# A change to a kernel

A Trainium2 kernel in Tile for eight cores. Each change is traced through the code before it is run; then its result is given, and at the end why.

## The inputs

From the reference program:

~~~python
D_MODEL = 1024
BATCH = 1
SEQ = 512
DEPTH = 1
CHUNK = 64
Q_BLOCK = 128
D_FF = 2816
EPS = 1e-6
GLA_HEADS = 4
GLA_DK = 48
GLA_DV = 96
GLA_RANK = 16
GLA_GATE_NORM = 16.0
DIFF_HEADS = 4
DIFF_DQK = 48
DIFF_DV = 96
CONV_DIM = 256
CONV_WIDTH = 3
NUM_BUCKETS = 32
MAX_DISTANCE = 128
GLA_WIDTH = GLA_HEADS * GLA_DV
DIFF_WIDTH = DIFF_HEADS * DIFF_DV
MIX_WIDTH = GLA_WIDTH + DIFF_WIDTH + CONV_DIM
IN_SPLITS = (GLA_HEADS * GLA_DK, GLA_HEADS * GLA_DK, GLA_WIDTH, GLA_RANK, GLA_WIDTH,
             DIFF_HEADS * 2 * DIFF_DQK, DIFF_HEADS * 2 * DIFF_DQK, DIFF_WIDTH,
             CONV_DIM, CONV_DIM, CONV_DIM)
N_IN = 3088
kernel_name = "hybrid_gla_diffattn_shortconv_macaron"
_drawn_inputs = setup_float32
def setup_float32(seed: int = 0) -> dict:
    key = jax.random.key(0)
    ks = jax.random.split(key, 32)
    f32 = jnp.float32
    def nrm(i, shape, scale):
        return jax.random.normal(ks[i], shape, f32) * scale
    def gain(i, shape):
        return 1.0 + 0.02 * jax.random.normal(ks[i], shape, f32)
    L = DEPTH
    return {
        "x": nrm(0, (BATCH, SEQ, D_MODEL), 1.0),
        "ffn1_norm": gain(1, (L, D_MODEL)),
        "ffn1_gate": nrm(2, (L, D_MODEL, D_FF), D_MODEL ** -0.5),
        "ffn1_up": nrm(3, (L, D_MODEL, D_FF), D_MODEL ** -0.5),
        "ffn1_down": nrm(4, (L, D_FF, D_MODEL), D_FF ** -0.5),
        "mix_norm": gain(5, (L, D_MODEL)),
        "w_in": nrm(6, (L, D_MODEL, N_IN), D_MODEL ** -0.5),
        "gla_gk_up": nrm(7, (L, GLA_RANK, GLA_HEADS * GLA_DK), GLA_RANK ** -0.5),
        "gla_gk_bias": nrm(8, (L, GLA_HEADS * GLA_DK), 0.1),
        "gla_norm": gain(9, (L, GLA_DV)),
        "diff_lambda_q1": nrm(10, (L, DIFF_DQK), 0.1),
        "diff_lambda_k1": nrm(11, (L, DIFF_DQK), 0.1),
        "diff_lambda_q2": nrm(12, (L, DIFF_DQK), 0.1),
        "diff_lambda_k2": nrm(13, (L, DIFF_DQK), 0.1),
        "diff_subln": gain(14, (L, DIFF_DV)),
        "rel_bias": nrm(15, (NUM_BUCKETS, DIFF_HEADS), 0.5),
        "conv_w": nrm(16, (L, CONV_WIDTH, CONV_DIM), CONV_WIDTH ** -0.5),
        "w_out": nrm(17, (L, MIX_WIDTH, D_MODEL), MIX_WIDTH ** -0.5),
        "ffn2_norm": gain(18, (L, D_MODEL)),
        "ffn2_gate": nrm(19, (L, D_MODEL, D_FF), D_MODEL ** -0.5),
        "ffn2_up": nrm(20, (L, D_MODEL, D_FF), D_MODEL ** -0.5),
        "ffn2_down": nrm(21, (L, D_FF, D_MODEL), D_FF ** -0.5),
        "final_norm": gain(22, (D_MODEL,)),
    }
def setup_float32(seed=0):
    import zlib
    import numpy as np
    out = dict(_drawn_inputs(seed))
    spreads = {}
    factors = {'ffn1_norm': 4.591,
     'gla_gk_bias': 4.232,
     'gla_norm': 8.0,
     'diff_subln': 7.666,
     'ffn2_norm': 8.0,
     'final_norm': 2.822}
    for name, (base, spread) in spreads.items():
        noise = np.random.default_rng([zlib.crc32(name.encode()), seed]).standard_normal(out[name].shape)
        drawn = base * np.exp(spread * noise) if base else spread * noise
        out[name] = __import__('jax').numpy.asarray(drawn.astype(out[name].dtype))
    for name, factor in factors.items():
        out[name] = (out[name] * factor).astype(out[name].dtype)
    return out
def setup_inputs():
    return {k: jnp.asarray(v).astype(jnp.bfloat16) for k, v in setup_float32(0).items()}
~~~

## The kernel

This version passes the check below.

~~~python
from concourse import mybir
import concourse.bass as bass
from concourse.masks import make_identity
ALU = mybir.AluOpType
AF = mybir.ActivationFunctionType
BF = mybir.dt.bfloat16
F32 = mybir.dt.float32
AX = mybir.AxisListType
EPS = 1e-6
LAM_INIT = 0.8 - 0.6
FF = 352
MT = [(0, 128), (128, 128), (256, 96)]
DK = 48
SEGS = [(-511, -91, 15), (-90, -64, 14), (-63, -46, 13), (-45, -32, 12), (-31, -23, 11),
        (-22, -16, 10), (-15, -12, 9), (-11, -8, 8), (-7, -7, 7), (-6, -6, 6), (-5, -5, 5),
        (-4, -4, 4), (-3, -3, 3), (-2, -2, 2), (-1, -1, 1), (0, 0, 0), (1, 1, 17), (2, 2, 18),
        (3, 3, 19), (4, 4, 20), (5, 5, 21), (6, 6, 22), (7, 7, 23), (8, 11, 24), (12, 15, 25),
        (16, 22, 26), (23, 31, 27), (32, 45, 28), (46, 63, 29), (64, 90, 30), (91, 128, 31)]
GROUPS = [list(range(8))]
O_GQ, O_GK, O_GV, O_LR, O_GG, O_DQ, O_DK, O_DV, O_CB, O_CC, O_CH = (
    0, 192, 384, 768, 784, 1168, 1552, 1936, 2320, 2576, 2832)
def input_shard_spec():
    s = ("core_a", "core_b", "hbm")
    return {
        "ffn1_gate": (None, None, s), "ffn1_up": (None, None, s), "ffn1_down": (None, s, None),
        "ffn2_gate": (None, None, s), "ffn2_up": (None, None, s), "ffn2_down": (None, s, None),
    }
def kt(g):
    return 2 * (g % 4) + g // 4
def kernel(tc, ins, outs):
    nc = tc.nc
    pid = nc.sync.partition_id()
    hd = pid % 4
    sd = pid // 4
    out = outs[0]
    from contextlib import ExitStack
    with ExitStack() as es:
        P = es.enter_context(tc.sbuf_pool(name="persist", bufs=1))
        W = es.enter_context(tc.sbuf_pool(name="work", bufs=2))
        pA = es.enter_context(tc.psum_pool(name="pA", bufs=3))
        pY = es.enter_context(tc.psum_pool(name="pY", bufs=2))
        pS = es.enter_context(tc.psum_pool(name="pS", bufs=3))
        DR = es.enter_context(tc.tile_pool(name="dr", bufs=1, space=bass.MemoryType.DRAM))
        ld = nc.sync.dma_start
        ident = P.tile([128, 128], BF, name="ident")
        make_identity(nc, ident[:])
        epst = P.tile([128, 1], F32, name="epst")
        nc.vector.memset(epst[:], EPS)
        nc.scalar.preload_act_table_set("natural_log_exp_and_others")
        xb = []
        for i in range(4):
            xb.append(P.tile([128, 1024], BF, name=f"xb{i}"))
        for i in range(2):
            ld(out=xb[i][:], in_=ins["x"][0, i * 128:(i + 1) * 128, :])
        gl = P.tile([24, 128], BF, name="gl")
        def ldg(n, nm):
            ld(out=gl[8 * n:8 * n + 8, :], in_=ins[nm][0].rearrange("(k p) -> k p", p=128))
        ldg(0, "ffn1_norm")
        def load_gu(n, step, engs):
            wg = P.tile([128, 8, FF], BF, name=f"wg{n}")
            wu = P.tile([128, 8, FF], BF, name=f"wu{n}")
            for a in range(0, 8, step):
                for c, (w, nm) in enumerate(((wg, f"ffn{n}_gate"), (wu, f"ffn{n}_up"))):
                    src = ins[nm][0].rearrange("(k p) f -> p k f", p=128)
                    engs[c].dma_start(out=w[:, a:a + step], in_=src[:, a:a + step])
            return wg, wu
        def load_d(n):
            wd = P.tile([128, 3, 1024], BF, name=f"wd{n}")
            d = ins[f"ffn{n}_down"][0]
            ld(out=wd[:, 0:2, :], in_=d[0:256, :].rearrange("(k p) f -> p k f", p=128))
            ld(out=wd[0:96, 2, :], in_=d[256:352, :])
            return (wd,)
        W1 = load_gu(1, 4, (nc.sync, nc.sync))
        ldg(1, "mix_norm")
        ldg(2, "ffn2_norm")
        for i in range(2, 4):
            ld(out=xb[i][:], in_=ins["x"][0, i * 128:(i + 1) * 128, :])
        W1 = W1 + load_d(1)
        xr = P.tile([128, 2, 256], BF, name="xr")
        xv = ins["x"][0].rearrange("(h r) d -> r h d", h=2)
        for j in range(4):
            ld(out=xr[32 * j:32 * j + 32], in_=xv[bass.ds(pid * 32, 32), :, j * 256:j * 256 + 256])
        xres = [xr[:, hf, :] for hf in range(2)]
        wi = P.tile([128, 8, 528], BF, name="wi")
        nc.vector.memset(wi[:, :, 48:64], 0.0)
        nc.vector.memset(wi[:, :, 176:192], 0.0)
        win = ins["w_in"]
        def ldw(dst0, off, n):
            ld(out=wi[:, :, dst0:dst0 + n],
               in_=win[0, :, bass.ds(off, n)].rearrange("(k p) f -> p k f", p=128))
        tab = P.tile([1, 32], BF, name="tab")
        ld(out=tab[:], in_=ins["rel_bias"][:, bass.ds(hd, 1)].rearrange("a b -> b a"))
        ldw(256, pid * 32 + O_CB, 32)
        ldw(288, pid * 32 + O_CC, 32)
        ldw(320, pid * 32 + O_CH, 32)
        ld(out=wi[:, :, 352:368], in_=win[0, :, O_LR:O_LR + 16].rearrange("(k p) f -> p k f", p=128))
        gup = P.tile([128, 48], BF, name="gup")
        ld(out=gup[96:112, :], in_=ins["gla_gk_up"][0, :, bass.ds(hd * 48, 48)])
        gbb = P.tile([48, 1], BF, name="gbb")
        ld(out=gbb[:], in_=ins["gla_gk_bias"][0, bass.ds(hd * 48, 48)].unsqueeze(1))
        ldw(128, hd * 96 + sd * 48 + O_DQ, 48)
        ldw(192, hd * 96 + sd * 48 + O_DK, 48)
        ldw(0, hd * 48 + O_GQ, 48)
        ldw(64, hd * 48 + O_GK, 48)
        ldw(384, hd * 96 + sd * 48 + O_GV, 48)
        ldw(432, hd * 96 + O_DV, 96)
        cwb = P.tile([96, 3], BF, name="cwb")
        ld(out=cwb[64:96, :], in_=ins["conv_w"][0, :, bass.ds(pid * 32, 32)].rearrange("w c -> c w"))
        lmv = P.tile([1, 4, 48], BF, name="lmv")
        for i, nm in enumerate(("diff_lambda_q1", "diff_lambda_q2", "diff_lambda_k1", "diff_lambda_k2")):
            ld(out=lmv[:, i, :], in_=ins[nm][0:1, :])
        tps = pS.tile([128, 24], BF, name="gtp", tag="s")
        nc.tensor.transpose(tps[:], gl[:], ident[0:24, 0:24])
        gT = P.tile([128, 3, 8], F32, name="gT")
        nc.vector.tensor_copy(gT[:].rearrange("p n k -> p (n k)"), tps[:])
        def rsqrt_(dst, src, scale, n=128):
            nc.scalar.activation(dst, src, AF.Ln, bias=epst[0:n, :], scale=scale)
            nc.scalar.activation(dst, dst, AF.Exp, scale=-0.5)
        def sigm(e, gc):
            nc.scalar.activation(e, gc, AF.Exp, scale=-1.0)
            nc.scalar.activation(e, e, AF.Ln, bias=1.0)
            nc.scalar.activation(e, e, AF.Exp, scale=-1.0)
        xT = []
        for hf in range(2):
            xT.append(P.tile([128, 8, 256], BF, name=f"xT{hf}"))
        def prep(hf):
            ss = W.tile([128, 2], F32, name="ss")
            for c in range(2):
                i = 2 * hf + c
                sq = W.tile([128, 1024], BF, name="sq")
                if c == 0 or hf == 1:
                    nc.scalar.activation(sq[:], xb[i][:], AF.Square, accum_out=ss[:, c:c + 1])
                else:
                    nc.vector.scalar_tensor_tensor(sq[:], xb[i][:], 1.0, xb[i][:], ALU.mult, ALU.mult,
                                                   accum_out=ss[:, c:c + 1])
            r = W.tile([128, 2], F32, name="r0")
            rsqrt_(r[:], ss[:], 1.0 / 1024)
            dg = W.tile([128, 2, 128], BF, name="dg0")
            for c in range(2):
                nc.vector.tensor_scalar(dg[:, c, :], ident[:], r[:, c:c + 1], None, ALU.mult)
            for q in range(4):
                ps = pY.tile([128, 2, 256], F32, name="xps", tag="y")
                for k in range(2):
                    kk = 2 * q + k
                    for c in range(2):
                        nc.tensor.matmul(ps[:, k, c * 128:c * 128 + 128],
                                         xb[2 * hf + c][:, kk * 128:kk * 128 + 128],
                                         dg[:, c, :], start=True, stop=True)
                for k in range(2):
                    kk = 2 * q + k
                    if k == 0:
                        last = nc.scalar.mul(xT[hf][:, kk, :], ps[:, k, :], gT[:, 0, kk:kk + 1])
                    else:
                        nc.vector.tensor_scalar(xT[hf][:, kk, :], ps[:, k, :], gT[:, 0, kk:kk + 1], None, ALU.mult)
            return last
        lastA = prep(0)
        def ffn(n, hf, rhs, wts, kout=False):
            wg, wu, wd = wts
            h = P.tile([128, 3, 256], BF, name=f"h{n}{hf}", tag=f"h{hf}")
            def mm(gu, m, c, k, first, last):
                o, sz = MT[m]
                nc.tensor.matmul(gu[0:sz, c, :].rearrange("p (b s q) -> p b s q", b=2, s=8),
                                 (wg, wu)[c][:, k, o:o + sz], rhs(k), start=first, stop=last)
            def act(gu, m):
                o, sz = MT[m]
                gc = W.tile([128, 256], F32, name="gc")
                e = W.tile([128, 256], F32, name="sg")
                nc.vector.tensor_scalar(gc[0:sz, :], gu[0:sz, 0, :], -80.0, None, ALU.max)
                sigm(e[0:sz, :], gc[0:sz, :])
                nc.vector.scalar_tensor_tensor(gc[0:sz, :], gc[0:sz, :], 0.5, gu[0:sz, 1, :], ALU.mult, ALU.mult)
                nc.vector.tensor_tensor(h[0:sz, m, :], gc[0:sz, :], e[0:sz, :], ALU.mult)
            if kout:
                gus = [pA.tile([128, 2, 256], F32, name="gu", tag="gu") for m in range(3)]
                for k in range(4):
                    for c in range(2):
                        for m in range(3):
                            mm(gus[m], m, c, k, k + c == 0, False)
                for m in range(3):
                    for c in range(2):
                        for k in range(4, 8):
                            mm(gus[m], m, c, k, False, k + c == 8)
                    act(gus[m], m)
            else:
                for m in range(3):
                    gu = pA.tile([128, 2, 256], F32, name="gu", tag="gu")
                    for c in range(2):
                        for g in range(8):
                            mm(gu, m, c, kt(g), g == 0, g == 7)
                    act(gu, m)
            ysb = P.tile([128, 4, 2, 256], BF, name=f"ysb{n}{hf}", tag=f"ysb{hf}")
            for b in range(2):
                for ch in range(2):
                    y = pY.tile([128, 512], F32, name="y", tag="y")
                    for m, (o, sz) in enumerate(MT):
                        nc.tensor.matmul(y[:], h[0:sz, m, b * 128:b * 128 + 128],
                                         wd[0:sz, m, ch * 512:ch * 512 + 512], start=m == 0, stop=m == 2)
                    dst = ysb[:, 2 * ch:2 * ch + 2, b, :]
                    src = y[:].rearrange("p (j t) -> p j t", j=2)
                    if ch == 0:
                        nc.scalar.copy(dst, src)
                    else:
                        nc.vector.tensor_copy(dst, src)
            yo = P.tile([128, 256], BF, name=f"yo{n}{hf}")
            src = ysb[:].rearrange("p j b t -> p (j b) t")
            with tc.collective(replica_groups=GROUPS, shared_outs=[yo[:]], shared_ins=[ysb[:]],
                               sems=1, stream=f"s{hf}") as cc:
                (recv,) = cc.sems
                inc = cc.remote_dma_broadcast_einops(
                    yo[:], src, remote_sem=recv, reduce="R (S p) g t -> S (g p) t", op=ALU.add,
                    sizes={"p": 16})
                cc.wait_inc(recv, inc, acquire=[yo[:]], acquire_for_writing=[ysb[:]])
            return yo
        def stats(x, nm):
            sq = W.tile([128, 256], BF, name="sqs")
            ss = W.tile([128, 1], F32, name="sss")
            nc.vector.scalar_tensor_tensor(sq[:], x[:], 1.0, x[:], ALU.mult, ALU.mult, accum_out=ss[:])
            ps = pS.tile([128, 1], F32, name="stp", tag="s")
            nc.tensor.matmul(ps[:], blk[:].rearrange("p a b -> p (a b)"), ss[:], start=True, stop=True)
            r = W.tile([128, 1], F32, name="rs")
            rsqrt_(r[:], ps[:], 1.0)
            return r
        def norm_T(x, gi, nm):
            r = stats(x, nm)
            xn = W.tile([128, 256], BF, name="xn")
            nc.vector.tensor_scalar(xn[:], x[:], r[:], None, ALU.mult)
            ps = pS.tile([128, 2, 128], BF, name="ntp", tag="s")
            for hh in range(2):
                nc.tensor.transpose(ps[:, hh, :], xn[:, hh * 128:hh * 128 + 128], ident[:])
            msg = P.tile([128, 8, 32], BF, name="msg" + nm)
            for hh in range(2):
                nc.vector.tensor_tensor(
                    msg[:, 4 * hh:4 * hh + 4, :], ps[:, hh, :].rearrange("p (j r) -> p j r", j=4),
                    gT[:, gi, :].rearrange("p (j h) -> p h j", h=2)[:, hh, :].unsqueeze(2)
                    .broadcast_to([128, 4, 32]), ALU.mult)
            return msg
        def gather(msg, nm, hf):
            xg = P.tile([128, 8, 8, 32], BF, name="xg" + nm)
            with tc.collective(replica_groups=GROUPS, shared_outs=[xg[:]], sems=1,
                               stream=f"s{hf}") as cc:
                (recv,) = cc.sems
                inc = cc.remote_dma_broadcast_einops(xg[:], msg[:], remote_sem=recv,
                                                     repeat="R p g f -> S p g R f")
                cc.wait_inc(recv, inc, acquire=[xg[:]])
            return xg
        def rhs_nat(t):
            return lambda k: t[:, k, :].rearrange("p (s b q) -> p b s q", b=2, q=16)
        def rhs_xg(t):
            return lambda k: t[:, (k % 2) * 4 + k // 2, :, :].rearrange("p s (b q) -> p b s q", b=2)
        S = P.tile([48, 48], F32, name="S")
        nc.vector.memset(S[:], 0.0)
        kc = P.tile([48, 512], BF, name="kc")
        zb = P.tile([96, 514], F32, name="zb")
        nc.vector.memset(zb[64:96, 0:2], 0.0)
        mx = []
        for hf in range(2):
            mx.append(P.tile([96, 8, 2, 32], BF, name=f"mx{hf}"))
            nc.vector.memset(mx[hf][32:64, :, 1, :], 0.0)
        vs = []
        for hf in range(2):
            vs.append(P.tile([128, 2, 144], BF, name=f"vs{hf}"))
        def gate(msg, hf):
            ps = pS.tile([128, 96], F32, name="gps", tag="s")
            for g in range(8):
                for h in range(4):
                    nc.tensor.matmul(ps[32 * h:32 * h + 32, :], msg[:, g, :],
                                     wgt[:, kt(g), 96 * h:96 * h + 96], start=g == 0, stop=g == 7,
                                     tile_position=(0, 32 * h))
            gc = W.tile([128, 96], F32, name="gcg")
            nc.vector.tensor_scalar(gc[:], ps[:], -80.0, None, ALU.max)
            e = W.tile([128, 96], F32, name="ge")
            sigm(e[:], gc[:])
            nc.vector.tensor_tensor(gc[:], gc[:], gnb[:], ALU.mult)
            gg = W.tile([128, 96], BF, name="gg")
            nc.vector.tensor_tensor(gg[:], e[:], gc[:], ALU.mult)
            pt = pS.tile([48, 2, 128], BF, name="gtp2", tag="s")
            for s in range(2):
                nc.tensor.transpose(pt[:, s, :], gg[:, 48 * s:48 * s + 48], ident[:])
            gt = P.tile([48, 8, 32], BF, name=f"gt{hf}")
            nc.vector.tensor_copy(gt[:].rearrange("p (s h) r -> p s (h r)", s=2), pt[:])
            return gt
        def mixer(hf, xg):
            X = [xg[:, (k % 2) * 4 + k // 2, :, :].rearrange("p s r -> p (s r)") for k in range(8)]
            def proj(c0, m, nm):
                ps = pA.tile([128, 256], F32, name=nm, tag="gu")
                for g in range(8):
                    nc.tensor.matmul(ps[0:m, :], wi[:, kt(g), c0:c0 + m], X[kt(g)],
                                     start=g == 0, stop=g == 7)
                return ps
            m = mx[hf]
            p3 = proj(256, 112, "p3")
            lr = W.tile([112, 256], BF, name="lr")
            nc.scalar.copy(lr[96:112, :], p3[96:112, :])
            cv = W.tile([96, 2, 256], F32, name="cv")
            nc.scalar.copy(cv[64:96, 0, :], p3[0:32, :])
            nc.scalar.copy(cv[64:96, 1, :], p3[32:64, :])
            z0 = 2 + hf * 256
            nc.vector.tensor_tensor(zb[64:96, z0:z0 + 256], p3[64:96, :], cv[64:96, 1, :], ALU.mult)
            zp = pS.tile([48, 256], F32, name="zp", tag="s")
            nc.tensor.matmul(zp[:], gup[96:112, :], lr[96:112, :], start=True, stop=True)
            m1 = W.tile([48, 256], F32, name="m1")
            nc.vector.tensor_scalar(m1[:], zp[:], gb[:], 0.0, ALU.add, ALU.min)
            e = W.tile([48, 256], F32, name="e")
            nc.scalar.activation(e[:], zp[:], AF.Abs, bias=gb[:])
            nc.scalar.activation(e[:], e[:], AF.Exp, scale=-1.0)
            nc.scalar.activation(e[:], e[:], AF.Ln, bias=1.0)
            nc.vector.tensor_tensor(m1[:], m1[:], e[:], ALU.subtract)
            bc = W.tile([48, 256], F32, name="bc")
            nc.vector.tensor_tensor_scan(bc[:], rmask[:], m1[:], 0.0, ALU.mult, ALU.add)
            bc4 = bc[:].rearrange("p (c t) -> p c t", c=4)
            d = W.tile([48, 256], F32, name="d")
            nc.vector.tensor_tensor(d[:].rearrange("p (c t) -> p c t", c=4), bc4,
                                    bc4[:, :, 31:32].broadcast_to([48, 4, 64]), ALU.subtract)
            nc.vector.tensor_scalar(d[:], d[:], -640.0, 640.0, ALU.max, ALU.min)
            eq = W.tile([48, 256], F32, name="eq")
            nc.scalar.activation(eq[:], d[:], AF.Exp, scale=1.0 / 16)
            ek = W.tile([112, 256], F32, name="ek")
            nc.scalar.activation(ek[64:112, :], d[:], AF.Exp, scale=-1.0 / 16)
            ev = W.tile([48, 4, 2], F32, name="ev")
            nc.scalar.activation(ev[:], bc[:].rearrange("p (c a t) -> p c a t", c=4, a=2)[:, :, :, 31],
                                 AF.Exp, scale=1.0 / 16)
            p1 = proj(0, 112, "p1")
            qt = W.tile([48, 256], BF, name="qt")
            nc.vector.scalar_tensor_tensor(qt[:], p1[0:48, :], DK ** -0.5, eq[:], ALU.mult, ALU.mult)
            ktl = W.tile([48, 256], BF, name="ktl")
            nc.vector.tensor_tensor(ktl[:], p1[64:112, :], ek[64:112, :], ALU.mult)
            v = vs[hf]
            for b in range(2):
                pv = pS.tile([128, 144], F32, name="pv", tag="s")
                for g in range(8):
                    k = kt(g)
                    nc.tensor.matmul(pv[:], X[k][:, b * 128:b * 128 + 128], wi[:, k, 384:528],
                                     start=g == 0, stop=g == 7)
                nc.scalar.copy(v[:, b, :], pv[:])
            p2 = proj(128, 112, "p2")
            dq = W.tile([48, 256], BF, name="dq")
            nc.scalar.mul(dq[:], p2[0:48, :], DK ** -0.5)
            nc.vector.tensor_copy(kc[:, hf * 256:hf * 256 + 256], p2[64:112, :])
            tp = pS.tile([128, 2, 48], BF, name="tp", tag="s")
            sp = pS.tile([128, 2, 128], F32, name="sp", tag="s")
            for b in range(2):
                nc.tensor.transpose(tp[:, b, :], ktl[:, b * 128:b * 128 + 128], ident[0:48, 0:48])
                nc.tensor.matmul(sp[:, b, :], ktl[:, b * 128:b * 128 + 128], qt[:, b * 128:b * 128 + 128],
                                 start=True, stop=True)
            kr = W.tile([128, 2, 48], BF, name="kr")
            nc.vector.tensor_copy(kr[:], tp[:])
            sm = W.tile([128, 2, 128], BF, name="sm")
            nc.vector.tensor_tensor(sm[:], sp[:], gmask[:].unsqueeze(1).broadcast_to([128, 2, 128]), ALU.mult)
            kvs = W.tile([48, 4, 48], F32, name="kvs")
            elr = eq[:].rearrange("p (c t) -> p c t", c=4)[:, :, 63:64]
            for b in range(2):
                kv = [pS.tile([48, 48], F32, name=f"kv{a}", tag="s") for a in range(2)]
                for a in range(2):
                    nc.tensor.matmul(kv[a][:], kr[64 * a:64 * a + 64, b, :], v[64 * a:64 * a + 64, b, 0:48],
                                     start=True, stop=True)
                    nc.vector.tensor_scalar(kvs[:, 2 * b + a, :], kv[a][:], elr[:, 2 * b + a, :], None, ALU.mult)
            sr = W.tile([48, 4, 48], BF, name="sr")
            for c in range(4):
                nc.vector.tensor_scalar(sr[:, c, :], S[:], ev[:, c, 0:1], None, ALU.mult)
                nc.vector.scalar_tensor_tensor(S[:], S[:], ev[:, c, 1:2], kvs[:, c, :], ALU.mult, ALU.add)
            op = pS.tile([48, 256], F32, name="op", tag="s")
            for b in range(2):
                nc.tensor.matmul(op[:, b * 128:b * 128 + 128], v[:, b, 0:48], sm[:, b, :],
                                 start=True, stop=False)
                for c in range(2):
                    o = b * 128 + c * 64
                    nc.tensor.matmul(op[:, o:o + 64], sr[:, 2 * b + c, :], qt[:, o:o + 64],
                                     start=False, stop=c == 1)
            nc.vector.tensor_copy(m[0:48, :, 1, :], op[:].rearrange("p (s r) -> p s r", s=8))
            y = W.tile([96, 256], F32, name="cy")
            nc.vector.tensor_scalar(y[64:96, :], zb[64:96, z0 - 2:z0 + 254], cw[64:96, 0:1], None, ALU.mult)
            nc.vector.scalar_tensor_tensor(y[64:96, :], zb[64:96, z0 - 1:z0 + 255], cw[64:96, 1:2], y[64:96, :],
                                           ALU.mult, ALU.add)
            nc.vector.scalar_tensor_tensor(y[64:96, :], zb[64:96, z0:z0 + 256], cw[64:96, 2:3], y[64:96, :],
                                           ALU.mult, ALU.add)
            nc.vector.tensor_tensor(m[64:96, :, 1, :], y[64:96, :].rearrange("p (s r) -> p s r", s=8),
                                    cv[64:96, 0, :].rearrange("p (s r) -> p s r", s=8), ALU.mult)
            for b in range(2):
                i = 2 * hf + b
                nk = 128 * (i + 1)
                ps = pY.tile([128, 512], F32, name="sc", tag="y")
                nc.tensor.matmul(ps[:, 0:nk], dq[:, b * 128:b * 128 + 128], kc[:, 0:nk], start=True, stop=False)
                nc.tensor.matmul(ps[:, 0:nk], jrev[:], BT[:, 512 - nk:512], start=False, stop=True)
                nm = W.tile([128, 1], F32, name="nm")
                nc.vector.tensor_reduce(nm[:], ps[:, 0:nk], AX.X, ALU.max, negate=True)
                pr = W.tile([128, 512], BF, name="pr")
                l = W.tile([128, 1], F32, name="l")
                nc.scalar.activation(pr[:, 0:nk], ps[:, 0:nk], AF.Exp, bias=nm[:], accum_out=l[:])
                nc.vector.reciprocal(l[:], l[:])
                dg = W.tile([128, 128], BF, name="dg")
                nc.vector.tensor_scalar(dg[:], ident[:], l[:], sgn[:], ALU.mult, ALU.mult)
                pt = pY.tile([128, 4, 128], F32, name="pt", tag="y")
                for kb in range(i + 1):
                    nc.tensor.matmul(pt[:, kb, :], pr[:, kb * 128:kb * 128 + 128], dg[:], start=True, stop=True)
                pts = W.tile([128, 4, 128], BF, name="pts")
                if b == 0:
                    nc.scalar.copy(pts[:, 0:i + 1, :], pt[:, 0:i + 1, :])
                else:
                    nc.vector.tensor_copy(pts[:, 0:i + 1, :], pt[:, 0:i + 1, :])
                ot = pS.tile([96, 128], F32, name="ot", tag="s")
                for kb in range(i + 1):
                    nc.tensor.matmul(ot[:], vs[kb // 2][:, kb % 2, 48:144], pts[:, kb, :],
                                     start=kb == 0, stop=kb == i)
                nc.vector.tensor_copy(m[:, 4 * b:4 * b + 4, 0, :], ot[:].rearrange("p (s r) -> p s r", s=4))
            rc = P.tile([96, 8, 2, 32], BF, name=f"rc{hf}")
            with tc.collective(replica_groups=GROUPS, shared_outs=[rc[:]], sems=1, stream=f"s{hf}") as cc:
                (recv,) = cc.sems
                inc = cc.remote_dma_broadcast_einops(
                    rc[:].rearrange("p r a b -> p r (a b)"), m[:].rearrange("p r a b -> p r (a b)"),
                    remote_sem=recv, rearrange="R p S f -> S p R f")
                cc.wait_inc(recv, inc, acquire=[rc[:]])
            return rc
        def owner(hf, rc, gt, x1):
            od = W.tile([96, 4, 32], F32, name="od")
            nc.vector.tensor_tensor(od[:], rc[:, 0:4, 0, :], rc[:, 4:8, 0, :], ALU.add)
            sq = W.tile([96, 4, 32], BF, name="osq")
            nc.scalar.activation(sq[:], od[:], AF.Square)
            sg = W.tile([48, 8, 32], BF, name="osg")
            nc.scalar.activation(sg[:], rc[0:48, :, 1, :], AF.Square)
            ps = pS.tile([96, 2, 128], F32, name="ops", tag="s")
            nc.tensor.matmul(ps[:, 0, :], onest[0:96, 0:96], sq[:].rearrange("p h r -> p (h r)"),
                             start=True, stop=True)
            for s in range(2):
                nc.tensor.matmul(ps[:, 1, :], onest[0:48, 0:96],
                                 sg[:, 4 * s:4 * s + 4, :].rearrange("p h r -> p (h r)"),
                                 start=s == 0, stop=s == 1)
            r = W.tile([96, 2, 128], F32, name="or")
            rsqrt_(r[:], ps[:], 1.0 / 96, 96)
            md = W.tile([96, 4, 32], BF, name="md")
            nc.vector.scalar_tensor_tensor(md[:].rearrange("p h r -> p (h r)"),
                                           od[:].rearrange("p h r -> p (h r)"), sln[:], r[:, 0, :],
                                           ALU.mult, ALU.mult)
            og = W.tile([48, 8, 32], F32, name="og")
            nc.vector.tensor_tensor(og[:], rc[0:48, :, 1, :], gt[:], ALU.mult)
            mg = W.tile([96, 8, 32], BF, name="mg")
            nc.vector.tensor_copy(mg[:], rc[:, :, 1, :])
            for s in range(2):
                nc.vector.tensor_tensor(mg[0:48, 4 * s:4 * s + 4, :], og[:, 4 * s:4 * s + 4, :],
                                        r[0:48, 1, :].rearrange("p (h r) -> p h r", h=4), ALU.mult)
            yp = pS.tile([128, 256], F32, name="yp", tag="s")
            lst = [(md[:, h, :], wod[:, h, :]) for h in range(4)] + \
                  [(mg[:, R, :], wog[:, R, :]) for R in range(8)]
            for n, (a, w) in enumerate(lst):
                for j in range(4):
                    nc.tensor.matmul(yp[32 * j:32 * j + 32, :], a, w[:, j * 256:j * 256 + 256],
                                     start=n == 0, stop=n == len(lst) - 1, tile_position=(0, 32 * j))
            x2 = P.tile([128, 256], F32, name=f"x2{hf}")
            nc.vector.tensor_tensor(x2[:], x1[:], yp[:], ALU.add)
            return x2
        def resid(x, y, nm):
            t = P.tile([128, 256], F32, name=nm)
            nc.vector.tensor_tensor(t[:], x, y[:], ALU.add)
            return t
        def final(hf, x2, yo):
            x3 = resid(x2[:], yo, f"x3{hf}")
            r = stats(x3, "f")
            o = P.tile([128, 256], BF, name=f"fo{hf}")
            nc.vector.scalar_tensor_tensor(o[:], x3[:], r[:], gf[:], ALU.mult, ALU.mult)
            fin = P.tile([128, 8, 256], BF, name=f"fin{hf}")
            with tc.collective(replica_groups=GROUPS, shared_outs=[fin[:]], sems=1, stream=f"s{hf}") as cc:
                (recv,) = cc.sems
                inc = cc.remote_dma_broadcast_einops(fin[:], o[:], remote_sem=recv, repeat="R p f -> S p R f")
                cc.wait_inc(recv, inc, acquire=[fin[:]])
            for j in range(4):
                eng = nc.sync if j % 2 == 0 else nc.scalar
                eng.dma_start(out=out[0, hf * 256:hf * 256 + 256, j * 256:j * 256 + 256]
                              .rearrange("(R q) t -> q R t", R=8), in_=fin[32 * j:32 * j + 32])
        x1, x2, xg, gt, rc, xg2, yo = ([None] * 2 for _ in range(7))
        yo[0] = ffn(1, 0, rhs_nat(xT[0]), W1, kout=True)
        with tc.issue_after(lastA.ins):
            prep(1)
        yo[1] = ffn(1, 1, rhs_nat(xT[1]), W1)
        jrev = P.tile([128, 128], BF, name="jrev")
        nc.gpsimd.memset(jrev[:], 0.0)
        nc.gpsimd.affine_select(out=jrev[:], in_=jrev[:], compare_op=ALU.not_equal, fill=1.0,
                                base=-127, pattern=[[1, 128]], channel_multiplier=1)
        gmask = P.tile([128, 128], BF, name="gmask")
        nc.gpsimd.memset(gmask[:], 1.0)
        nc.gpsimd.affine_select(out=gmask[:], in_=gmask[:], compare_op=ALU.is_ge, fill=0.0,
                                base=0, pattern=[[1, 128]], channel_multiplier=-1)
        nc.gpsimd.memset(gmask[0:64, 64:128], 0.0)
        rmask = P.tile([48, 256], F32, name="rmask")
        nc.vector.memset(rmask[:], 1.0)
        nc.vector.memset(rmask[:].rearrange("p (c t) -> p c t", c=4)[:, :, 0:1], 0.0)
        onest = P.tile([128, 128], BF, name="onest")
        nc.vector.memset(onest[:], 1.0)
        i32 = P.tile([128, 32], F32, name="i32")
        nc.vector.tensor_reduce(i32[:], ident[:].rearrange("p (j r) -> p r j", j=4), AX.X, ALU.add)
        blk = P.tile([128, 4, 32], F32, name="blk")
        nc.vector.tensor_scalar(blk[:], i32[:].unsqueeze(1).broadcast_to([128, 4, 32]),
                                1.0 / 1024, None, ALU.mult)
        wgt = P.tile([128, 8, 384], BF, name="wgt")
        ld(out=wgt[:], in_=win[0, :, O_GG:O_GG + 384].rearrange("(k p) f -> p k f", p=128))
        gnb = P.tile([128, 96], BF, name="gnb")
        ld(out=gnb[:], in_=ins["gla_norm"][0].partition_broadcast(128))
        slb = P.tile([96, 1], BF, name="slb")
        ld(out=slb[:], in_=ins["diff_subln"][0].unsqueeze(1))
        wog = P.tile([96, 8, 1024], BF, name="wog")
        wo = ins["w_out"][0]
        for s in range(2):
            a = wo[s * 48:s * 48 + 64, :]
            ld(out=wog[0:64, 4 * s:4 * s + 4, :],
               in_=bass.AP(a.tensor, a.offset, [[1024, 64], [96 * 1024, 4], [1, 1024]]))
        ld(out=wog[64:96, :, :], in_=wo[768:1024, :].rearrange("(r p) f -> p r f", p=32))
        wod = P.tile([96, 4, 1024], BF, name="wod")
        ld(out=wod[:], in_=wo[384:768, :].rearrange("(h p) f -> p h f", p=96))
        W2 = load_gu(2, 4, (nc.sync, nc.sync)) + load_d(2)
        gf = P.tile([128, 256], BF, name="gf")
        for j in range(4):
            ld(out=gf[32 * j:32 * j + 32, :],
               in_=ins["final_norm"][j * 256:j * 256 + 256].partition_broadcast(32))
        gb = P.tile([48, 1], F32, name="gb")
        nc.vector.tensor_copy(gb[:], gbb[:])
        cw = P.tile([96, 3], F32, name="cw")
        nc.vector.tensor_copy(cw[64:96, :], cwb[64:96, :])
        sln = P.tile([96, 1], F32, name="sln")
        nc.vector.tensor_scalar(sln[:], slb[:], 1.0 - LAM_INIT, None, ALU.mult)
        lp = P.tile([1, 2, 48], F32, name="lp")
        nc.vector.tensor_tensor(lp[:], lmv[:, 0:2, :], lmv[:, 2:4, :], ALU.mult)
        l2 = P.tile([1, 2], F32, name="l2")
        nc.vector.tensor_reduce(l2[:], lp[:], AX.X, ALU.add)
        nc.scalar.activation(l2[:], l2[:], AF.Exp)
        l3 = P.tile([1, 2], F32, name="l3")
        nc.vector.memset(l3[:, 0:1], 1.0)
        nc.vector.scalar_tensor_tensor(l3[:, 1:2], l2[:, 1:2], -LAM_INIT, l2[:, 0:1], ALU.add, ALU.subtract)
        ld_d = DR.tile([1, 2], F32, name="lamd")
        ld(out=ld_d[:], in_=l3[:])
        sgn = P.tile([128, 1], F32, name="sgn")
        ld(out=sgn[:], in_=ld_d[0, bass.ds(sd, 1)].partition_broadcast(128))
        tv = P.tile([1, 640], BF, name="tv")
        for lo, hi, b in SEGS:
            n = hi - lo + 1
            nc.vector.tensor_copy(tv[:, lo + 511:lo + 511 + n], tab[:, b:b + 1].broadcast_to([1, n]))
        tvd = DR.tile([1, 640], BF, name="tvd")
        ld(out=tvd[:], in_=tv[:])
        BT = P.tile([128, 512], BF, name="BT")
        a = tvd[0:1, 0:512]
        ld(out=BT[:], in_=bass.AP(a.tensor, a.offset, [[1, 128], [1, 512]]))
        nc.vector.memset(BT[64:128, 448:512], -1e30)
        def pre(hf):
            x1[hf] = resid(xres[hf], yo[hf], f"x1{hf}")
            msg = norm_T(x1[hf], 1, f"a{hf}")
            xg[hf] = gather(msg, f"a{hf}", hf)
            return msg
        def post(hf):
            x2[hf] = owner(hf, rc[hf], gt[hf], x1[hf])
            xg2[hf] = gather(norm_T(x2[hf], 2, f"b{hf}"), f"b{hf}", hf)
        msg0 = pre(0)
        msg1 = pre(1)
        rc[0] = mixer(0, xg[0])
        gt[0] = gate(msg0, 0)
        post(0)
        rc[1] = mixer(1, xg[1])
        gt[1] = gate(msg1, 1)
        post(1)
        for hf in range(2):
            y2 = ffn(2, hf, rhs_xg(xg2[hf]), W2)
            final(hf, x2[hf], y2)
~~~

## The check

Each version is built for the chip and then run in the instruction-level simulator with its race detector on. The run must end, and the outputs must be finite and agree with the reference within bounds. A version can fail by a data race, a semaphore race, a deadlock, NaN or inf, wrong values, a read of memory that it has not written, or a refusal by the build. The simulator fills memory that was never written with NaN and refuses most reads of bytes that still belong to an earlier tile. Tile gives a tile its slot at its first write; tiles of one tag take their slots in the order in which the code first writes them, while other ready work may be reordered; a deadlock over slots is found when the kernel is built.

## Change 1, to the kernel above

~~~diff
--- before.py
+++ after.py
@@ -52,27 +52,26 @@
             xb.append(P.tile([128, 1024], BF, name=f"xb{i}"))
         for i in range(2):
             ld(out=xb[i][:], in_=ins["x"][0, i * 128:(i + 1) * 128, :])
-        gl = P.tile([24, 128], BF, name="gl")
+        gl1 = P.tile([8, 128], BF, name="gl1")
+        ld(out=gl1[:], in_=ins["ffn1_norm"][0].rearrange("(k p) -> k p", p=128))
+        gl = P.tile([16, 128], BF, name="gl")
         def ldg(n, nm):
             ld(out=gl[8 * n:8 * n + 8, :], in_=ins[nm][0].rearrange("(k p) -> k p", p=128))
-        ldg(0, "ffn1_norm")
-        def load_gu(n, step, engs):
+        def load_gu(n, step, engs, add=lambda t: None):
             wg = P.tile([128, 8, FF], BF, name=f"wg{n}")
             wu = P.tile([128, 8, FF], BF, name=f"wu{n}")
             for a in range(0, 8, step):
                 for c, (w, nm) in enumerate(((wg, f"ffn{n}_gate"), (wu, f"ffn{n}_up"))):
                     src = ins[nm][0].rearrange("(k p) f -> p k f", p=128)
-                    engs[c].dma_start(out=w[:, a:a + step], in_=src[:, a:a + step])
+                    add(engs[c].dma_start(out=w[:, a:a + step], in_=src[:, a:a + step]))
             return wg, wu
-        def load_d(n):
+        def load_d(n, add=lambda t: None):
             wd = P.tile([128, 3, 1024], BF, name=f"wd{n}")
             d = ins[f"ffn{n}_down"][0]
-            ld(out=wd[:, 0:2, :], in_=d[0:256, :].rearrange("(k p) f -> p k f", p=128))
-            ld(out=wd[0:96, 2, :], in_=d[256:352, :])
+            add(ld(out=wd[:, 0:2, :], in_=d[0:256, :].rearrange("(k p) f -> p k f", p=128)))
+            add(ld(out=wd[0:96, 2, :], in_=d[256:352, :]))
             return (wd,)
         W1 = load_gu(1, 4, (nc.sync, nc.sync))
-        ldg(1, "mix_norm")
-        ldg(2, "ffn2_norm")
         for i in range(2, 4):
             ld(out=xb[i][:], in_=ins["x"][0, i * 128:(i + 1) * 128, :])
         W1 = W1 + load_d(1)
@@ -81,13 +80,16 @@
         for j in range(4):
             ld(out=xr[32 * j:32 * j + 32], in_=xv[bass.ds(pid * 32, 32), :, j * 256:j * 256 + 256])
         xres = [xr[:, hf, :] for hf in range(2)]
+        ldg(0, "mix_norm")
+        ldg(1, "ffn2_norm")
         wi = P.tile([128, 8, 528], BF, name="wi")
         nc.vector.memset(wi[:, :, 48:64], 0.0)
         nc.vector.memset(wi[:, :, 176:192], 0.0)
         win = ins["w_in"]
+        late = []
         def ldw(dst0, off, n):
-            ld(out=wi[:, :, dst0:dst0 + n],
-               in_=win[0, :, bass.ds(off, n)].rearrange("(k p) f -> p k f", p=128))
+            late.append(ld(out=wi[:, :, dst0:dst0 + n],
+                           in_=win[0, :, bass.ds(off, n)].rearrange("(k p) f -> p k f", p=128)))
         tab = P.tile([1, 32], BF, name="tab")
         ld(out=tab[:], in_=ins["rel_bias"][:, bass.ds(hd, 1)].rearrange("a b -> b a"))
         ldw(256, pid * 32 + O_CB, 32)
@@ -98,21 +100,58 @@
         ld(out=gup[96:112, :], in_=ins["gla_gk_up"][0, :, bass.ds(hd * 48, 48)])
         gbb = P.tile([48, 1], BF, name="gbb")
         ld(out=gbb[:], in_=ins["gla_gk_bias"][0, bass.ds(hd * 48, 48)].unsqueeze(1))
-        ldw(128, hd * 96 + sd * 48 + O_DQ, 48)
-        ldw(192, hd * 96 + sd * 48 + O_DK, 48)
-        ldw(0, hd * 48 + O_GQ, 48)
-        ldw(64, hd * 48 + O_GK, 48)
-        ldw(384, hd * 96 + sd * 48 + O_GV, 48)
-        ldw(432, hd * 96 + O_DV, 96)
-        cwb = P.tile([96, 3], BF, name="cwb")
-        ld(out=cwb[64:96, :], in_=ins["conv_w"][0, :, bass.ds(pid * 32, 32)].rearrange("w c -> c w"))
         lmv = P.tile([1, 4, 48], BF, name="lmv")
         for i, nm in enumerate(("diff_lambda_q1", "diff_lambda_q2", "diff_lambda_k1", "diff_lambda_k2")):
             ld(out=lmv[:, i, :], in_=ins[nm][0:1, :])
-        tps = pS.tile([128, 24], BF, name="gtp", tag="s")
-        nc.tensor.transpose(tps[:], gl[:], ident[0:24, 0:24])
+        ldw(128, hd * 96 + sd * 48 + O_DQ, 48)
+        ldw(192, hd * 96 + sd * 48 + O_DK, 48)
+        cwb = P.tile([96, 3], BF, name="cwb")
+        wgt = P.tile([128, 8, 384], BF, name="wgt")
+        gnb = P.tile([128, 96], BF, name="gnb")
+        slb = P.tile([96, 1], BF, name="slb")
+        wog = P.tile([96, 8, 1024], BF, name="wog")
+        wod = P.tile([96, 4, 1024], BF, name="wod")
+        wo = ins["w_out"][0]
+        gf = P.tile([128, 256], BF, name="gf")
+        def late_loads(n, trig):
+            del late[:]
+            add = late.append
+            if n == 0:
+                ldw(384, hd * 96 + sd * 48 + O_GV, 48)
+                ldw(432, hd * 96 + O_DV, 96)
+                ldw(0, hd * 48 + O_GQ, 48)
+                ldw(64, hd * 48 + O_GK, 48)
+                add(ld(out=cwb[64:96, :],
+                       in_=ins["conv_w"][0, :, bass.ds(pid * 32, 32)].rearrange("w c -> c w")))
+            elif n == 1:
+                v = win[0, :, O_GG:O_GG + 384].rearrange("(k p) f -> p k f", p=128)
+                for a in range(2):
+                    add(ld(out=wgt[:, 4 * a:4 * a + 4, :], in_=v[:, 4 * a:4 * a + 4, :]))
+                add(ld(out=gnb[:], in_=ins["gla_norm"][0].partition_broadcast(128)))
+                add(ld(out=slb[:], in_=ins["diff_subln"][0].unsqueeze(1)))
+                for s in range(2):
+                    a = wo[s * 48:s * 48 + 64, :]
+                    add(ld(out=wog[0:64, 4 * s:4 * s + 4, :],
+                           in_=bass.AP(a.tensor, a.offset, [[1024, 64], [96 * 1024, 4], [1, 1024]])))
+            elif n == 2:
+                add(ld(out=wog[64:96, :, :], in_=wo[768:1024, :].rearrange("(r p) f -> p r f", p=32)))
+                add(ld(out=wod[:], in_=wo[384:768, :].rearrange("(h p) f -> p h f", p=96)))
+            else:
+                W2.extend(load_gu(2, 4, (nc.sync, nc.sync), add) + load_d(2, add))
+                for j in range(4):
+                    add(ld(out=gf[32 * j:32 * j + 32, :],
+                           in_=ins["final_norm"][j * 256:j * 256 + 256].partition_broadcast(32)))
+            for t in late:
+                tc.add_manual_dep(t.ins, trig.ins.name,
+                                  mybir.DependencyInfo(mybir.DependencyClass.Sync, mybir.DependencyReason.DATA),
+                                  reason="load behind a send")
+        W2 = []
         gT = P.tile([128, 3, 8], F32, name="gT")
-        nc.vector.tensor_copy(gT[:].rearrange("p n k -> p (n k)"), tps[:])
+        def gains(src, n0, n):
+            tps = pS.tile([128, 16], BF, name="gtp", tag="s")
+            nc.tensor.transpose(tps[:, 0:8 * n], src[:], ident[0:8 * n, 0:8 * n])
+            nc.vector.tensor_copy(gT[:, n0:n0 + n, :].rearrange("p n k -> p (n k)"), tps[:, 0:8 * n])
+        gains(gl1, 0, 1)
         def rsqrt_(dst, src, scale, n=128):
             nc.scalar.activation(dst, src, AF.Ln, bias=epst[0:n, :], scale=scale)
             nc.scalar.activation(dst, dst, AF.Exp, scale=-0.5)
@@ -153,7 +192,9 @@
                     else:
                         nc.vector.tensor_scalar(xT[hf][:, kk, :], ps[:, k, :], gT[:, 0, kk:kk + 1], None, ALU.mult)
             return last
-        lastA = prep(0)
+        prep(0)
+        prep(1)
+        trigs = {}
         def ffn(n, hf, rhs, wts, kout=False):
             wg, wu, wd = wts
             h = P.tile([128, 3, 256], BF, name=f"h{n}{hf}", tag=f"h{hf}")
@@ -187,28 +228,31 @@
                         for g in range(8):
                             mm(gu, m, c, kt(g), g == 0, g == 7)
                     act(gu, m)
-            ysb = P.tile([128, 4, 2, 256], BF, name=f"ysb{n}{hf}", tag=f"ysb{hf}")
-            for b in range(2):
+            ysb = P.tile([128, 2, 4, 256], BF, name=f"ysb{n}{hf}", tag=f"ysb{hf}")
+            rcv = P.tile([128, 8, 256], BF, name=f"rcv{n}{hf}", tag=f"rcv{hf}")
+            with tc.collective(replica_groups=GROUPS, shared_outs=[rcv[:]], sems=1, stream=f"s{hf}") as cc:
+                (recv,) = cc.sems
+                inc = 0
                 for ch in range(2):
-                    y = pY.tile([128, 512], F32, name="y", tag="y")
-                    for m, (o, sz) in enumerate(MT):
-                        nc.tensor.matmul(y[:], h[0:sz, m, b * 128:b * 128 + 128],
-                                         wd[0:sz, m, ch * 512:ch * 512 + 512], start=m == 0, stop=m == 2)
-                    dst = ysb[:, 2 * ch:2 * ch + 2, b, :]
-                    src = y[:].rearrange("p (j t) -> p j t", j=2)
-                    if ch == 0:
-                        nc.scalar.copy(dst, src)
-                    else:
-                        nc.vector.tensor_copy(dst, src)
-            yo = P.tile([128, 256], BF, name=f"yo{n}{hf}")
-            src = ysb[:].rearrange("p j b t -> p (j b) t")
-            with tc.collective(replica_groups=GROUPS, shared_outs=[yo[:]], shared_ins=[ysb[:]],
-                               sems=1, stream=f"s{hf}") as cc:
-                (recv,) = cc.sems
-                inc = cc.remote_dma_broadcast_einops(
-                    yo[:], src, remote_sem=recv, reduce="R (S p) g t -> S (g p) t", op=ALU.add,
-                    sizes={"p": 16})
-                cc.wait_inc(recv, inc, acquire=[yo[:]], acquire_for_writing=[ysb[:]])
+                    for b in range(2):
+                        y = pY.tile([128, 512], F32, name="y", tag="y")
+                        for m, (o, sz) in enumerate(MT):
+                            nc.tensor.matmul(y[:], h[0:sz, m, b * 128:b * 128 + 128],
+                                             wd[0:sz, m, ch * 512:ch * 512 + 512], start=m == 0, stop=m == 2)
+                        dst = ysb[:, ch].rearrange("p (j b) t -> p b j t", b=2)[:, b]
+                        src = y[:].rearrange("p (j t) -> p j t", j=2)
+                        if b == 0:
+                            nc.scalar.copy(dst, src)
+                        else:
+                            nc.vector.tensor_copy(dst, src)
+                    inc += cc.remote_dma_broadcast_einops(
+                        rcv[64 * ch:64 * ch + 64], ysb[:, ch], remote_sem=recv,
+                        rearrange="R (S p) g t -> S (g p) R t", sizes={"p": 16})
+                cc.wait_inc(recv, inc, acquire=[rcv[:]])
+            trigs[n, hf] = cc.last_trigger
+            yo = pS.tile([128, 256], F32, name="yo", tag="s")
+            for R in range(8):
+                nc.tensor.matmul(yo[:], ident[:], rcv[:, R, :], start=R == 0, stop=R == 7)
             return yo
         def stats(x, nm):
             sq = W.tile([128, 256], BF, name="sqs")
@@ -241,6 +285,7 @@
                 inc = cc.remote_dma_broadcast_einops(xg[:], msg[:], remote_sem=recv,
                                                      repeat="R p g f -> S p g R f")
                 cc.wait_inc(recv, inc, acquire=[xg[:]])
+            trigs[nm] = cc.last_trigger
             return xg
         def rhs_nat(t):
             return lambda k: t[:, k, :].rearrange("p (s b q) -> p b s q", b=2, q=16)
@@ -455,7 +500,7 @@
             r = stats(x3, "f")
             o = P.tile([128, 256], BF, name=f"fo{hf}")
             nc.vector.scalar_tensor_tensor(o[:], x3[:], r[:], gf[:], ALU.mult, ALU.mult)
-            fin = P.tile([128, 8, 256], BF, name=f"fin{hf}")
+            fin = P.tile([128, 8, 256], BF, name=f"fin{hf}", tag=f"rcv{hf}")
             with tc.collective(replica_groups=GROUPS, shared_outs=[fin[:]], sems=1, stream=f"s{hf}") as cc:
                 (recv,) = cc.sems
                 inc = cc.remote_dma_broadcast_einops(fin[:], o[:], remote_sem=recv, repeat="R p f -> S p R f")
@@ -466,8 +511,8 @@
                               .rearrange("(R q) t -> q R t", R=8), in_=fin[32 * j:32 * j + 32])
         x1, x2, xg, gt, rc, xg2, yo = ([None] * 2 for _ in range(7))
         yo[0] = ffn(1, 0, rhs_nat(xT[0]), W1, kout=True)
-        with tc.issue_after(lastA.ins):
-            prep(1)
+        gains(gl, 1, 2)
+        late_loads(0, trigs[1, 0])
         yo[1] = ffn(1, 1, rhs_nat(xT[1]), W1)
         jrev = P.tile([128, 128], BF, name="jrev")
         nc.gpsimd.memset(jrev[:], 0.0)
@@ -488,26 +533,6 @@
         blk = P.tile([128, 4, 32], F32, name="blk")
         nc.vector.tensor_scalar(blk[:], i32[:].unsqueeze(1).broadcast_to([128, 4, 32]),
                                 1.0 / 1024, None, ALU.mult)
-        wgt = P.tile([128, 8, 384], BF, name="wgt")
-        ld(out=wgt[:], in_=win[0, :, O_GG:O_GG + 384].rearrange("(k p) f -> p k f", p=128))
-        gnb = P.tile([128, 96], BF, name="gnb")
-        ld(out=gnb[:], in_=ins["gla_norm"][0].partition_broadcast(128))
-        slb = P.tile([96, 1], BF, name="slb")
-        ld(out=slb[:], in_=ins["diff_subln"][0].unsqueeze(1))
-        wog = P.tile([96, 8, 1024], BF, name="wog")
-        wo = ins["w_out"][0]
-        for s in range(2):
-            a = wo[s * 48:s * 48 + 64, :]
-            ld(out=wog[0:64, 4 * s:4 * s + 4, :],
-               in_=bass.AP(a.tensor, a.offset, [[1024, 64], [96 * 1024, 4], [1, 1024]]))
-        ld(out=wog[64:96, :, :], in_=wo[768:1024, :].rearrange("(r p) f -> p r f", p=32))
-        wod = P.tile([96, 4, 1024], BF, name="wod")
-        ld(out=wod[:], in_=wo[384:768, :].rearrange("(h p) f -> p h f", p=96))
-        W2 = load_gu(2, 4, (nc.sync, nc.sync)) + load_d(2)
-        gf = P.tile([128, 256], BF, name="gf")
-        for j in range(4):
-            ld(out=gf[32 * j:32 * j + 32, :],
-               in_=ins["final_norm"][j * 256:j * 256 + 256].partition_broadcast(32))
         gb = P.tile([48, 1], F32, name="gb")
         nc.vector.tensor_copy(gb[:], gbb[:])
         cw = P.tile([96, 3], F32, name="cw")
@@ -545,7 +570,10 @@
             x2[hf] = owner(hf, rc[hf], gt[hf], x1[hf])
             xg2[hf] = gather(norm_T(x2[hf], 2, f"b{hf}"), f"b{hf}", hf)
         msg0 = pre(0)
+        late_loads(1, trigs["a0"])
+        late_loads(2, trigs[1, 1])
         msg1 = pre(1)
+        late_loads(3, trigs["a1"])
         rc[0] = mixer(0, xg[0])
         gt[0] = gate(msg0, 0)
         post(0)
~~~

### Trace

1. The diff hunk by hunk.
 - `gl` shrinks from [24,128] to [16,128], and a new `gl1` [8,128] takes `ffn1_norm`. `load_gu` and `load_d` gain an `add` callback.
 - `ldg(0/1, ...)` for `mix_norm` and `ffn2_norm` move behind `xr`; `ldw` appends to `late`.
 - Four `ldw` calls and `cwb` move into `late_loads(0, ...)`. Tiles `wgt`, `gnb`, `slb`, `wog`, `wod`, `gf` are named early and loaded by `late_loads(1..3, ...)` with manual dependencies. `gains` replaces one transpose by two.
 - `prep(0)` and `prep(1)` run back to back, without `issue_after`.
 - `ffn`: `ysb` becomes [128,2,4,256]; `rcv{n}{hf}` [128,8,256] receives two rearranging sends on one semaphore; `yo` becomes a PSUM tile, tag "s", summed by eight identity matmuls.
 - `gather` records `last_trigger`; `fin` takes tag `rcv{hf}`.
 - The old block of weight loads after `blk` is removed; the `late_loads` calls stand after `yo[0]`, `pre(0)` and `pre(1)`.

2. Gains. `gl1` transposes [8,128] with `ident[0:8, 0:8]` into `tps[:, 0:8]`, then into `gT[:, 0:1, :]`. `gains(gl, 1, 2)` uses 16 rows and fills `gT[:, 1:3, :]`. Rows 0..7 hold `mix_norm` and rows 8..15 hold `ffn2_norm`. `norm_T(..., 1, ...)` and `norm_T(..., 2, ...)` read exactly these. `prep` reads only index 0, written before it. The indices agree.

3. Send layout. Output partition of `y` is S*16+q for block b. `ysb[:, ch]` viewed as "(j b)" puts column group j, block b at g = 2j+b. The send gives destination row 64*ch + 16*g + q = 64*ch + 32*j + 16*b + q. First trip ch=0, j=0, b=0: rows 0..15. Middle, ch=0, j=1, b=1: rows 48..63. Last, ch=1, j=1, b=1: rows 112..127. The old order was 32*J + 16*b + q with J = 2*ch + j, so the rows match `xr`, whose block j' sits at 32*j'. Each destination is [64,8,256], R in the free dimension, and the two ch ranges are disjoint.

4. Sum in PSUM. For R = 0..7, `nc.tensor.matmul(yo[:], ident[:], rcv[:, R, :], start=R == 0, stop=R == 7)` adds 256 fp32 columns, 1 KiB, inside one bank. Both operands are bf16 in SBUF. `resid` then reads `x` from SBUF and `yo` from PSUM: one PSUM input, which the Trainium skill allows for a VectorE instruction (two would not work). Legal.

5. Can `yo` exhaust the three "s" slots? First-write order: gtp in slot 0, `yo[0]` in slot 1, the second gtp in slot 2, `yo[1]` in the slot freed by the first gtp. `pre(0)` reads `yo[0]` in `resid` before stp and ntp are needed; the second gtp is freed by its copy. At most two `yo` tiles are held, leaving a third slot to cycle until `pre(1)` frees `yo[1]`. In the second FFN one `yo` is consumed by `final` before the next. No slot cycle appears.

6. Reuse of `ysb` and `rcv`. `shared_ins` and `acquire_for_writing` are gone. The later write to tag `ysb0` comes in `ffn(2, 0, ...)`, long after the first send, and both sends read `ysb` as an ordinary operand. `rcv1`, `rcv2` and `fin` share one slot, each declared in `shared_outs`, with the reads of `rcv` ahead of the next tile's first write. The collective's handshake is not printed, so nothing is concluded against it. On the semaphore, `inc` totals both sends before one `wait_inc`, so a partial count does not satisfy the wait.

7. Manual dependencies. Each late load is tied to a trigger that precedes it in the code. `trigs[1,0]` needs `W1` and `xT`, `trigs["a0"]` needs the first receive, `trigs[1,1]` and `trigs["a1"]` likewise need nothing loaded behind them on the sync queue. `W2` is filled by `late_loads(3, ...)` before `ffn(2, ...)` unpacks three items. No cycle among printed loads.

8. Moved loads: who writes each tile before its first read, in code order?
 - `cwb`: `late_loads(0, trigs[1, 0])` stands before `nc.vector.tensor_copy(cw[64:96, :], cwb[64:96, :])`. Good.
 - `wi` columns: all loaded by `late_loads(0)`, read in `mixer`. Good.
 - `wgt`, `gnb`: loaded by `late_loads(1)` after `pre(0)`, read in `gate`, later. Good.
 - `wog`, `wod`: loaded by `late_loads(1)` and `(2)`, read in `owner`. Good.
 - `gf`: `late_loads(3)`, read in `final`. Good.
 - `slb`: read by `nc.vector.tensor_scalar(sln[:], slb[:], 1.0 - LAM_INIT, None, ALU.mult)`.

9. Where does that `sln` line stand? It follows the `cw` copy in the setup section, between hunks, so it is unchanged and precedes `msg0 = pre(0)`. The only writer of `slb` is now `add(ld(out=slb[:], in_=ins["diff_subln"][0].unsqueeze(1)))` in the `n == 1` branch, called after `msg0 = pre(0)`. The removed block held the old load, ahead of `sln`. Does any other line write `slb`? None; the early line only makes the tile.

10. Consequence. Dependencies follow the order in which the code issues accesses, so the load becomes a write after the read; no edge makes `sln` wait for it. Besides, that load waits for `trigs["a0"]`, and no printed line makes `sln` wait for that. `slb` receives its slot at its first write, which comes after the read, so the multiply takes [96,1] bytes that no instruction has written for this tile. Were NaN let through, it would pass through `sln` into `md` and the outputs; the unwritten read comes earlier.

11. Space: four `yo` tiles of 512 bytes leave SBUF, `fin` shares with `rcv`, and `gl1` adds 256 bytes. No growth.

12. Weighing. The send layout, PSUM sum, slots and triggers hold on the printed lines. The read of `slb` ahead of its only load is certain on every schedule and comes early. The forecast is a failure by a read of memory never written. A builder complaint about the same read, or NaN in `sln`, would be the alternative face of the same fault.

Verdict before the run: it reads memory that it has not written, or goes out of bounds (chance of passing: 4 in 100).

### Result

The version read memory that it had not written, or went out of bounds.

~~~text
concourse.bass_interp.WorkerFailure: Worker process crashed during simulation: 1 (exit code 1), 2 (exit code 1), 3 (exit code 1), 4 (exit code 1), 5 (exit code 1), 6 (exit code 1), 7 (exit code 1), 8 (exit code 1)
Worker 1 raised RuntimeError: Attempt to read data for sbuf tensor slb_171 (id: 26) accessed memory that's uninitialized
(The other workers' errors are in this exception's `raised`, and on stderr.)
~~~

## Trying a fix

Steps 9 and 10 found this fault: `slb_171` (id: 26) is the `slb` tile, and the message's uninitialized read is the `sln` multiply. All eight workers crashed; worker 1's text is the one shown. The load belongs in the `n == 0` branch, issued before `sln`.

~~~diff
--- before.py
+++ after.py
@@ -124,4 +124,5 @@
                 add(ld(out=cwb[64:96, :],
                        in_=ins["conv_w"][0, :, bass.ds(pid * 32, 32)].rearrange("w c -> c w")))
+                add(ld(out=slb[:], in_=ins["diff_subln"][0].unsqueeze(1)))
             elif n == 1:
                 v = win[0, :, O_GG:O_GG + 384].rearrange("(k p) f -> p k f", p=128)
@@ -129,5 +130,4 @@
                     add(ld(out=wgt[:, 4 * a:4 * a + 4, :], in_=v[:, 4 * a:4 * a + 4, :]))
                 add(ld(out=gnb[:], in_=ins["gla_norm"][0].partition_broadcast(128)))
-                add(ld(out=slb[:], in_=ins["diff_subln"][0].unsqueeze(1)))
                 for s in range(2):
                     a = wo[s * 48:s * 48 + 64, :]
~~~

`late_loads(0, trigs[1, 0])` precedes `sln`, so the multiply now waits for the load. It still stands behind a send, and the `cw` copy already waits for `cwb` in the same group, so no new kind of wait appears. Space is unchanged, and the other late tiles are loaded before their readers. The remaining risk is a hidden fault in the reuse of `ysb` or `rcv`, or in the manual dependencies. Chance of passing: 80 in 100.

The patched version passed the check.

The pass confirms that the early load cures the `slb` fault, though the patched version was not run on a chip. The patch adds the order that the read needs. It gives up only the wait of this one load for `trigs["a0"]`; the load still waits for `trigs[1, 0]`. Moving the `sln` multiply, with its tile, behind `late_loads(1, trigs["a0"])` and ahead of `post(0)` would be another place to mend.

## Why change 1 failed

The deciding rule is Tile's: dependencies come from the access history in code order, so a read traced ahead of a load gets no wait for it from that history. Before the change, the load stood ahead of the multiply, and that order alone gave the read its wait.

On a chip, `sln` would hold whatever bytes lay there, and `owner` multiplies `od` by it to make `md`. This was not run on a chip.

The trace in hindsight. Steps 8 to 10 decided it, by asking for the writer of each moved tile and then where its reader stands.

Step 8 is false in "`wi` columns: all loaded by `late_loads(0)`". That call loads only columns 384:432, 432:528, 0:48 and 64:112. Columns 256:352, 352:368, 128:176 and 192:240 are loaded earlier, and two memsets write 48:64 and 176:192. All precede `mixer`, so the conclusion stands. Step 10's "[96,1] bytes" is loose: the tile holds 96 bf16 values, which are 192 bytes; the finding is unaffected.

Step 6 left the collective's handshake open because it is not printed. The failing run does not settle it; the patched version keeps those lines and passed in the simulator.

To carry over. When loads are moved into a helper that is called in stages, find each tile's first reader, small setup reads included, and check that the stage holding its load is called before that reader in code order; naming the tile early does not help.
